# A change to a kernel

A Trainium2 kernel in Tile for eight cores. Each change is traced through the code before it is run; then its result is given, and at the end why.

## The inputs

From the reference program:

~~~python
D_MODEL = 2048
BATCH = 1
SEQ = 1024
DEPTH = 2
GRID_W = 64
CTX_LEN = 256
HEAD_DIM = 128
HALF_DIM = HEAD_DIM // 2
AXIS_FREQS = HEAD_DIM // 4
ROPE_THETA = 10000.0
N_HEADS_A = 8
N_KV_A = 2
N_HEADS_B = 8
N_KV_B = 2
G_A = N_HEADS_A // N_KV_A
G_B = N_HEADS_B // N_KV_B
Q_BLOCK = 128
WINDOW = 128
BAND = Q_BLOCK + 2 * WINDOW
ATTN_SCALE = HEAD_DIM ** -0.5
NEG_INF = -1e30
Q_W = (N_HEADS_A + N_HEADS_B) * HEAD_DIM
KV_A_W = N_KV_A * HEAD_DIM
KV_B_W = N_KV_B * HEAD_DIM
KV_W = 2 * KV_A_W + 2 * KV_B_W
ATTN_WIDTH = Q_W
EVEN_IN = Q_W + KV_W + ATTN_WIDTH
POOL_WIDTH = D_MODEL
POOL_SIZES = (2, 4, 8, 16)
N_POOL_GROUPS = len(POOL_SIZES)
POOL_GROUP = POOL_WIDTH // N_POOL_GROUPS
ODD_IN = 2 * POOL_WIDTH
EPS = 1e-6
N_EVEN = (DEPTH + 1) // 2
N_ODD = DEPTH // 2
kernel_name = 'hybrid_dit_gqa_window_pool_prefix'
_drawn_inputs = setup_float32
def setup_float32(seed: int = 0) -> dict:
    key = jax.random.key(0)
    ks = jax.random.split(key, 24)
    f32 = jnp.float32
    def nrm(k, shape, s):
        return jax.random.normal(k, shape, f32) * s
    return {
        'x': nrm(ks[0], (BATCH, SEQ, D_MODEL), 1.0),
        'c': nrm(ks[1], (BATCH, D_MODEL), 1.0),
        'ctx': nrm(ks[2], (BATCH, CTX_LEN, D_MODEL), 1.0),
        'c_ctx': nrm(ks[3], (D_MODEL,), 1.0),
        'ev_mod_w': nrm(ks[4], (N_EVEN, D_MODEL, 3 * D_MODEL), 0.5 * D_MODEL ** -0.5),
        'ev_mod_b': nrm(ks[5], (N_EVEN, 3 * D_MODEL), 0.02),
        'ev_pre_g': 1.0 + nrm(ks[6], (N_EVEN, D_MODEL), 0.05),
        'ev_post_g': 1.0 + nrm(ks[7], (N_EVEN, D_MODEL), 0.05),
        'ev_w_in': nrm(ks[8], (N_EVEN, D_MODEL, EVEN_IN), D_MODEL ** -0.5),
        'ev_q_norm': 1.0 + nrm(ks[9], (N_EVEN, HEAD_DIM), 0.05),
        'ev_k_norm': 1.0 + nrm(ks[10], (N_EVEN, HEAD_DIM), 0.05),
        'ev_sink': nrm(ks[11], (N_EVEN, N_HEADS_B), 0.5),
        'ev_w_out': nrm(ks[12], (N_EVEN, ATTN_WIDTH, D_MODEL), ATTN_WIDTH ** -0.5),
        'od_mod_w': nrm(ks[13], (N_ODD, D_MODEL, 3 * D_MODEL), 0.5 * D_MODEL ** -0.5),
        'od_mod_b': nrm(ks[14], (N_ODD, 3 * D_MODEL), 0.02),
        'od_pre_g': 1.0 + nrm(ks[15], (N_ODD, D_MODEL), 0.05),
        'od_post_g': 1.0 + nrm(ks[16], (N_ODD, D_MODEL), 0.05),
        'od_w_in': nrm(ks[17], (N_ODD, D_MODEL, ODD_IN), D_MODEL ** -0.5),
        'od_pool_w': nrm(ks[18], (N_ODD, N_POOL_GROUPS, POOL_GROUP, POOL_GROUP), POOL_GROUP ** -0.5),
        'od_pool_scale': 1.0 + nrm(ks[19], (N_ODD, POOL_WIDTH), 0.1),
        'od_w_out': nrm(ks[20], (N_ODD, POOL_WIDTH, D_MODEL), POOL_WIDTH ** -0.5),
    }
def setup_float32(seed=0):
    import zlib
    import numpy as np
    out = dict(_drawn_inputs(seed))
    spreads = {}
    factors = {'ev_pre_g': 3.188,
     'ev_post_g': 3.586,
     'ev_q_norm': 8.0,
     'ev_k_norm': 8.0,
     'ev_sink': 64.0,
     'od_mod_b': 2.739,
     'od_pre_g': 2.758,
     'od_post_g': 3.972}
    for name, (base, spread) in spreads.items():
        noise = np.random.default_rng([zlib.crc32(name.encode()), seed]).standard_normal(out[name].shape)
        drawn = base * np.exp(spread * noise) if base else spread * noise
        out[name] = __import__('jax').numpy.asarray(drawn.astype(out[name].dtype))
    for name, factor in factors.items():
        out[name] = (out[name] * factor).astype(out[name].dtype)
    return out
def setup_inputs():
    return {k: jnp.asarray(v).astype(jnp.bfloat16) for k, v in setup_float32(0).items()}
~~~

## The kernel

This version passes the check below. Parts that the changes do not touch are left out, as marked.

~~~python
from contextlib import ExitStack
import numpy as np
import ml_dtypes
from concourse import bass, mybir
from concourse.libnrt import (
    PhysicalAddress,
    get_dma_mask_from_physical,
    logical_to_physical_core_id,
)
F32 = mybir.dt.float32
F16 = mybir.dt.float16
BF = mybir.dt.bfloat16
ACTF = mybir.ActivationFunctionType
ALU = mybir.AluOpType
AX = mybir.AxisListType
POOL = mybir.EngineType.Pool
SP = mybir.EngineType.SP
EPS = 1e-6
SCALE = 128.0 ** -0.5
D = 2048
KT = 16
PACE = 3
PE, ACT, DVE = mybir.EngineType.PE, mybir.EngineType.Activation, mybir.EngineType.DVE
DEP = mybir.DependencyInfo(mybir.DependencyClass.Sync, mybir.DependencyReason.DATA)
def input_shard_spec():
    rows = ("core_a", "core_b")
    return {
        "x": (None, rows, None),
        "ctx": (None, rows, None),
        "ev_sink": (None, "hbm"),
        "od_pool_w": (None, "hbm", None, None),
        "od_pool_scale": (None, "hbm"),
        "od_w_out": (None, "hbm", None),
    }
# ... lines 35 to 47 left out
def _mask_consts():
    m = np.zeros((8, 128, 2, 256), np.float32)
    for pid in range(8):
        j, c = pid // 2, pid % 2
        blk = [2 * j, 2 * j + 1]
        for r in range(2):
            q = blk[r] * 128 + np.arange(128)
            outer = blk[r] + (1 if r else -1)
            for s, kb in enumerate((outer, blk[1 - r])):
                k = kb * 128 + np.arange(128)
# ... lines 58 to 71 left out
            def band(t_in):
                inside = (t_in[:, None] >= lo[None]) & (t_in[:, None] < hi[None])
                return inside / (hi - lo)[None] - (t_in[:, None] == t_out[None])
# ... lines 75 to 78 left out
def _peer(arm, r):
    src = int(arm) % 128
    dst = logical_to_physical_core_id(arm.logical - arm.logical % 8 + r, arm.node_id_4)
    pa = PhysicalAddress.from_phys(dst)
    return pa.rid, pa.pnc, get_dma_mask_from_physical(src, dst)
def _take(mask, n, taken=0):
    free = [e for e in range(16) if mask >> e & 1 and not taken >> e & 1]
    assert len(free) >= n, (mask, n, taken)
    return sum(1 << e for e in free[:n])
def kernel(tc, ins, outs):
# ... lines 89 to 100 left out
    fin = nc.dram_tensor("fin_gather", [1024, D], BF)
    g_row = nc.dram_tensor("g_row", [8, 256], F16)
    es = ExitStack()
    with es:
        order = ExitStack()
        def manual(*engines):
            order.close()
            order.enter_context(tc.manual_schedule(engines={SP, *engines}))
# ... lines 109 to 112 left out
        wk = es.enter_context(tc.sbuf_pool(name="wk", bufs=2))
        sm = es.enter_context(tc.sbuf_pool(name="sm", bufs=3))
        m1g = sb.tile([32, 256], F32, name="m1g")
        m2g = sb.tile([32, 256], F32, name="m2g")
        kvx = sb.tile([128, 2, 4, 640], F16, name="kvx")
        kx, vx = kvx[:, 0], kvx[:, 1]
        ro = [sb.tile([128, D], F16, name=f"ro{r}") for r in range(2)]
        halo = sb.tile([16, 1024], F16, name="halo")
# ... lines 121 to 127 left out
        x1 = [sb.tile([128, D], F16, name=f"x1_{r}") for r in range(2)]
        hh = sb.tile([128, 2, KT * 128], F16, name="hh")
        po = sb.tile([128, D], F16, name="po")
        gpg = sb.tile([128, D], F16, name="gpg")
        def send(dst, src, sem, rid, pnc, mask_, local=None):
            cc.remote_dma(dst, src, remote_sem=sem, pid=pnc, routing_id=rid, dma_engine_mask=mask_, local_sem=local)
        e1 = ExitStack()
        ep = e1.enter_context(tc.sbuf_pool(name="ep", bufs=1))
        hT = ep.tile([128, KT, 320], F16, name="hT")
        e2 = ExitStack()
        kp = e2.enter_context(tc.sbuf_pool(name="kp", bufs=1, reuse_waits="tile"))
        tkc, tks, tqc, tqs = (kp.tile([128, 2, 2, 128], F32, name=n) for n in ("tkc", "tks", "tqc", "tqs"))
        e0 = ExitStack()
        e0p = e0.enter_context(tc.sbuf_pool(name="e0p", bufs=1))
        def wtile(shape=(128, KT, 512)):
            return wp.tile(list(shape), BF, name="w", tag="w")
        def const(name, src, shape, dt, eng=pool):
            t = cst.tile(shape, dt, name=name)
            eng.dma_start(out=t[:], in_=src)
            return t
        xb = [sb.tile([128, D], BF, name=f"xb{r}") for r in range(2)]
        cv = cst.tile([128, 2, KT], BF, name="cv")
# ... lines 150 to 154 left out
        pg = cst.tile([40, 128], BF, name="pg")
# ... lines 156 to 159 left out
        snk = cst.tile([1, 4], BF, name="snk")
        postb = cst.tile([32, 256], BF, name="postb")
# ... lines 162 to 164 left out
        mb = cst.tile([1, 2, 3, 256], BF, name="mb")
# ... lines 166 to 180 left out
        nhalf = cst.tile([128, 8], F32, name="nhalf")
# ... lines 182 to 185 left out
        ones = cst.tile([1, 128], BF, name="ones")
        dve.memset(ones[:], 1.0)
        def rstd_of(ssq, n, width):
            ms = sm.tile([128, 8], F32, name="ms", tag="ms")
            dve.tensor_scalar(ms[:, :width], ssq, 1.0 / n, EPS, ALU.mult, ALU.add)
            rs = sm.tile([128, 8], F32, name="rs", tag="rs")
            pool.tensor_tensor(rs[:, :width], ms[:, :width], nhalf[:, :width], ALU.pow)
            return rs
        e3 = ExitStack()
        mmp = e3.enter_context(tc.psum_pool(name="mm1", bufs=5))
        tpp = e3.enter_context(tc.psum_pool(name="tp1", bufs=3))
        def mm():
            return mmp.tile([128, 512], F32, name="mm", tag="mm")
        def tp(dt=F16):
            return tpp.tile([128, 2048 // mybir.dt.size(dt)], dt, name="tp", tag="mm")
        cs = cst.tile([128, KT, 64], F16, name="cs")
        dve.memset(cs[:], 0.0)
        th = sm.tile([128, 2, KT], F32, name="th", tag="th")
        sl = sm.tile([128, 2, KT], F32, name="sl", tag="sl")
        xT = e0p.tile([128, KT, 320], F16, name="xT")
        ssx = cst.tile([128, 4], F32, name="ssx")
        dve.memset(ssx[:], 1.0)
        gm = mm()
        warm = mm()
        def heat(n):
            for _ in range(n):
                pe.matmul(warm[:], po[:, 0:128], hot, start=True, stop=True)
        def gemv(ks):
            for k in ks:
                for g in range(4):
                    v, third = g // 2, g % 2
                    pe.matmul(gm[32 * g:32 * g + 32, 0:256], cs[:, k, 32 * v:32 * v + 32], wm1[:, k, third * 256:(third + 1) * 256],
                              start=False, stop=(k == KT - 1), tile_position=(0, 32 * g))
        def flip(xh, rows, r):
            for k0 in range(0, KT, 8):
                t = tp()
                tv = t[:].rearrange("p (k r) -> p k r", k=8)
                for k in range(8):
                    pe.transpose(tv[:, k, :rows], xh[:rows, (k0 + k) * 128:(k0 + k + 1) * 128], i16[:rows, :rows])
                e = act.copy if (k0 == 0 or r == 1) else dve.tensor_copy
                e(xT[:, k0:k0 + 8, r * 128:r * 128 + rows], tv[:, :, :rows])
        def square(src, rows, cols, acc, eng):
            if eng is act:
                act.activation(x1[0][:rows, cols], src[:rows, cols], ACTF.Square, accum_out=acc)
            else:
                dve.scalar_tensor_tensor(x1[1][:rows, cols], src[:rows, cols], 1.0, src[:rows, cols], ALU.mult, ALU.mult,
                                         accum_out=acc)
# ... lines 233 to 236 left out
        for g in range(4):
            pe.matmul(gm[32 * g:32 * g + 32, 0:256], ones[0:1, 0:32], mb[0:1, 0, g % 2, :], start=True, stop=False, tile_position=(0, 32 * g))
        square(xb[0], 128, slice(0, 1024), ssx[:, 0:1], act)
        square(xb[0], 128, slice(1024, D), ssx[:, 1:2], dve)
# ... lines 241 to 248 left out
        pgT = cst.tile([128, 40], F32, name="pgT")
        dve.tensor_copy(pgT[:], pgt[:, 0:40])
        psh = cst.tile([128, 8], F32, name="psh")
# ... lines 252 to 256 left out
        m1 = wk.tile([128, 256], F32, name="m1", tag="jd", bufs=1)
        act.copy(m1[:], gm[:, 0:256])
        gate16 = cst.tile([1, 8], F16, name="gate16")
        mark = cst.tile([1, 8], F32, name="mark")
# ... lines 261 to 271 left out
        def load(dst, src, pace=PACE):
            paced.append(sp.dma_start(out=dst, in_=src))
            if len(paced) > pace:
                tc.add_manual_dep(paced[-1].ins, paced[-1 - pace].ins.name, DEP, reason="pace")
        def load_part(t, w, base, stride, hs=range(4)):
            for h in hs:
                load(t[:, h * 4:(h + 1) * 4, :],
                     w[0, :, bass.ds(cc_ * stride + base, 512)].rearrange(
                         "(k p) n -> p k n", p=128)[:, h * 4:(h + 1) * 4, :])
            return t
        def load_cols(w, base, stride):
            return load_part(wtile(), w, base, stride)
# ... lines 284 to 287 left out
        rope = wk.tile([128, 2, 2, 128], F32, name="rope", tag="jd", bufs=1)
        pool.dma_start(out=rope[:], in_=c_rope[bass.ds(ppid, 1), :, :, :, :].rearrange("o p r s n -> p (o r) s n"))
        load_part(wqa, win, 0, 512, range(1, 4))
        tc.add_manual_dep(paced[-3].ins, sent.ins.name, DEP, reason="sends first")
        cx = wk.tile([128, D], BF, name="cx", tag="jk", bufs=1)
# ... lines 293 to 301 left out
        mask = cst.tile([128, 2, 256], BF, name="mask")
        sp.dma_start(out=mask[:], in_=c_mask[bass.ds(pid, 1), :, :, :].rearrange("o p r n -> p (o r) n"))
        wza = wtile()
        load_part(wza, win, 3072, 512, range(0, 3))
        def load_rows(src):
            t = wtile((128, 4, D))
            for k in range(4):
                load(t[:, k, :], src.rearrange("(k p) n -> p k n", p=128)[:, k, :])
            return t
# ... lines 311 to 314 left out
        shT = cst.tile([128, 2, 16], F32, name="shT")
        scT = cst.tile([128, 2, 16], F32, name="scT")
# ... lines 317 to 322 left out
        def q_mm(br, r, q=None, ks=range(KT)):
            w = (wqa, wqb)[br]
            q = mm() if q is None else q
            for k in ks:
                pe.matmul(q[:], hT[:, k, r * 128:(r + 1) * 128], w[:, k, :], start=(k == 0), stop=(k == KT - 1))
            return q
        def h_row(k, r, eng):
            rows = slice(r * 128, (r + 1) * 128)
            if eng is act:
                act.activation(hT[:, k, rows], xT[:, k, rows], ACTF.Identity, scale=scT[:, 0, k:k + 1], bias=shT[:, 0, k:k + 1])
            else:
                dve.tensor_scalar(hT[:, k, rows], xT[:, k, rows], scT[:, 0, k:k + 1], shT[:, 0, k:k + 1], ALU.mult, ALU.add)
        for k in range(KT):
            h_row(k, 0, dve)
        qa = [mm() for _ in range(2)]
        q_mm(0, 0, qa[0], range(0, 8))
        flip(hh[:, 1, :], 128, 1)
        q_mm(0, 0, qa[0], range(8, KT))
        for k in range(KT):
            h_row(k, 1, dve if k % 2 else act)
        q_mm(0, 1, qa[1])
        ssc = cst.tile([64, 1], F32, name="ssc")
        square(cx, 64, slice(0, D), ssc[:], act)
        msc = cst.tile([64, 2], F32, name="msc")
# ... lines 347 to 355 left out
        dve.tensor_scalar(hh[0:64, 0, :], cx[0:64, :], msc[:, 1:2], None, ALU.mult)
        kvp = [mm() for _ in range(3)]
        def kv_mm(r, ks):
            for k in ks:
                if r < 2:
                    pe.matmul(kvp[r][:], hT[:, k, r * 128:(r + 1) * 128], wkv[:, k, :], start=(k == 0), stop=(k == KT - 1))
                    continue
                for br in range(2):
                    pe.matmul(kvp[2][64 * br:64 * br + 64, 0:256], hT[:, k, 256:320], wkv[:, k, br * 256:(br + 1) * 256],
                              start=(k == 0), stop=(k == KT - 1), tile_position=(0, 64 * br))
        for k in range(12):
            kv_mm(0, (k,))
            kv_mm(1, (k,))
            if k == 7:
                flip(hh[:, 0, :], 64, 2)
                for kk in range(KT):
                    dve.tensor_scalar(hT[:, kk, 256:320], xT[:, kk, 256:320], scT[:, 1, kk:kk + 1], shT[:, 1, kk:kk + 1], ALU.mult, ALU.add)
        e0.close()
        kw = e2.enter_context(tc.sbuf_pool(name="kw", bufs=2, reuse_waits="tile"))
# ... lines 375 to 377 left out
        qT = sb.tile([128, 2, 2, 4, 128], F16, name="qT")
        rsq = sb.tile([128, 2, 4], F32, name="rsq")
        def k_rope(r):
            kv = kvp[r]
            rk = sm.tile([128, 2], F32, name="rk", tag="rk")
            dve.memset(rk[:], 1.0)
            jk = wk.tile([128, D], BF, name="jk", tag="jk", bufs=1)
            ssq = sm.tile([128, 1], F32, name="ssq", tag="ssq")
            act.activation(jk[:, 0:128], kv[:, 0:128], ACTF.Square, accum_out=ssq[:])
            ms = sm.tile([128, 8], F32, name="ms", tag="ms")
# ... lines 388 to 390 left out
            t1 = kw.tile([128, 4, 128], F16, name="t1", tag="t1")
            t2 = kw.tile([128, 4, 128], F16, name="t2", tag="t2")
# ... lines 393 to 398 left out
            rot = kw.tile([128, 4, 128], F16, name="rot", tag="rot")
            dve.tensor_tensor(rot[:, 0:2, :], t1[:, 0:2, :], rk[:].unsqueeze(2).to_broadcast([128, 2, 128]), ALU.mult)
            return rot
        def k_ctx():
            kv = kvp[2]
            act.copy(vx[:, 0, 384:512], kv[:, 128:256])
            jk = wk.tile([128, D], BF, name="jk", tag="jk", bufs=1)
            ssq = sm.tile([128, 1], F32, name="ssq", tag="ssq")
            act.activation(jk[0:64, 0:128], kv[0:64, 0:128], ACTF.Square, accum_out=ssq[0:64, :])
            ms = sm.tile([128, 8], F32, name="ms", tag="ms")
            rs = sm.tile([128, 8], F32, name="rs", tag="rs")
            dve.tensor_scalar(ms[0:64, 0:1], ssq[0:64, :], 1.0 / 128, EPS, ALU.mult, ALU.add)
            pool.tensor_tensor(rs[0:64, 0:1], ms[0:64, 0:1], nhalf[0:64, 0:1], ALU.pow)
            rot = wk.tile([128, 128], F16, name="dg", tag="dg")
# ... lines 413 to 415 left out
        def q_rope(q, br, r):
            qv = q[:].rearrange("p (h n) -> p h n", h=4)
            if br == 0:
                jk = wk.tile([128, D], BF, name="jk", tag="jk", bufs=1)
                ssq4 = sm.tile([128, 4], F32, name="ssq4", tag="ssq4")
                for h in range(4):
                    act.activation(jk[:, h * 128:(h + 1) * 128], qv[:, h, :], ACTF.Square, accum_out=ssq4[:, h:h + 1])
                ms = sm.tile([128, 8], F32, name="ms", tag="ms")
                dve.tensor_scalar(ms[:, 0:4], ssq4[:], 1.0 / 128, EPS, ALU.mult, ALU.add)
                pool.tensor_tensor(rsq[:, r, :], ms[:, 0:4], nhalf[:, 0:4], ALU.pow)
            t1 = kw.tile([128, 4, 128], F16, name="t1", tag="t1")
            t2 = kw.tile([128, 4, 128], F16, name="t2", tag="t2")
# ... lines 428 to 431 left out
            rot = kw.tile([128, 4, 128], F16, name="rot", tag="rotq")
            dve.tensor_tensor(rot[:], t1[:], t2[:], ALU.add)
            return rot
        def q_flip(rot, br, r):
            t = tp()
            for h in range(4):
                pe.transpose(t[:, h * 128:(h + 1) * 128], rot[:, h, :], i16[:])
            act.copy(qT[:, br, r, :, :], t[:, 0:512].rearrange("p (h n) -> p h n", h=4))
        zs = sb.tile([128, 8, 256], F16, name="zs")
        def z_mm(z, blocks, x):
            for col, w, h in blocks:
                for k in range(KT):
                    pe.matmul(z[:, col * 128:(col + 1) * 128], w[:, k, h * 128:(h + 1) * 128], x(k),
                              start=(k == 0), stop=(k == KT - 1))
        def z_act(z, n):
            t = wk.tile([128, 512], F16, name="tz", tag="tz")
            act.activation(t[:, 0:n], z[:, 0:n], ACTF.Tanh, scale=0.5)
            return t
        def z_out(t, z, n, dst):
            dve.scalar_tensor_tensor(dst, t[:, 0:n].rearrange("p (b q) -> p b q", q=128), 1.0,
                                     z[:, 0:n].rearrange("p (b q) -> p b q", q=128), ALU.add, ALU.mult)
# ... lines 453 to 455 left out
        def exchange(kind, sem, local=None):
            for arm in tc.SwitchCoreId([POOL], n=128):
                me = arm.logical % 8
                j, c = me // 2, me % 2
                taken = 0
                for jj in sorted((x for x in range(4) if x != j), key=lambda x: x // 2 == j // 2):
                    rid, pnc, m = _peer(arm, 2 * jj + c)
                    m = _take(m, 8 if jj // 2 == j // 2 else 4, taken)
                    taken |= m
                    lo, hi = {1: (128, 640), 2: (128, 512), 3: (0, 512)}[(jj - j) % 4]
                    send(kvx[:, kind, (j - jj) % 4, lo:hi], kvx[:, kind, 0, lo:hi], sem, rid, pnc, m, local)
                if local is not None:
                    cc.wait_inc(local, 16, acquire_for_writing=[kvx[:, kind, 0, :]])
            cc.wait_inc(sem, 16, acquire=[kvx[:, kind, 1:4, :]], expected_ns=5000)
        exchange(1, s_v, s_l[2])
        qb = [mm()]
        q_mm(1, 0, qb[0])
        ktp = tp()
# ... lines 474 to 483 left out
        sent = pool.memset(mark[0:1, 0:1], 0.0)
        load_part(wza, win, 3072, 512, range(3, 4))
        tc.add_manual_dep(paced[-1].ins, sent.ins.name, DEP, reason="sends first")
        wzb = load_cols(win, 4096, 512)
# ... lines 488 to 491 left out
            tv = t[:].rearrange("p k (g n) -> p k g n", g=2)
            for g, (nm, third) in enumerate(pair):
                for h in range(2):
                    load(tv[:, h * 8:(h + 1) * 8, g, :],
                         ins[nm][0, :, bass.ds(pid * 256 + third * 2048, 256)].rearrange(
                             "(p k) n -> p k n", p=128)[:, h * 8:(h + 1) * 8, :])
            wm2.append(tv)
        sp.dma_start(out=postb[0::4, :], in_=ins["ev_post_g"][0, :].rearrange("(r n) -> r n", r=8))
        sp.dma_start(out=postb[3::4, :], in_=ins["od_post_g"][0, :].rearrange("(r n) -> r n", r=8))
        manual(PE, ACT, DVE)
        q_flip(rots[0], 0, 0)
        q_flip(rots[1], 0, 1)
        rot = q_rope(qb[0], 1, 0)
        q = q_mm(1, 1)
        q_flip(rot, 1, 0)
        rot = q_rope(q, 1, 1)
        z = tpp.tile([128, 512], F32, name="z0", tag="mm")
        for ks in (range(12), range(12, KT)):
            if ks[0]:
                q_flip(rot, 1, 1)
            for h in range(4):
                for k in ks:
                    pe.matmul(z[:, h * 128:(h + 1) * 128], wza[:, k, h * 128:(h + 1) * 128], hT[:, k, 0:128],
                              start=(h + k == 0), stop=(k == KT - 1 and h == 3))
        z_out(z_act(z, 512), z, 512, zs[:, 0:4, 0:128])
        rvc = sb.tile([128, 2, 256], F16, name="rvc")
        rav = vx.rearrange("p (b q) n -> p b q n", q=2)
        for br in range(2):
            for q in range(2):
                d = pool.tensor_copy(rvc[64 * q:64 * q + 64, :, br * 128:(br + 1) * 128], rav[64 * br:64 * br + 64, :, q, 384:512])
                tc.add_manual_dep(d.ins, sent.ins.name, DEP, reason="after the mark")
        e3.close()
        e2.close()
        e4 = ExitStack()
        sap = e4.enter_context(tc.psum_pool(name="sa_", bufs=1, reuse_waits="tile"))
        sbp = e4.enter_context(tc.psum_pool(name="sb_", bufs=1, reuse_waits="tile"))
        mmp = tpp = e4.enter_context(tc.psum_pool(name="mma", bufs=3, reuse_waits="tile"))
        ap_ = e4.enter_context(tc.sbuf_pool(name="att", bufs=2, reuse_waits="tile"))
        def outer(t, r):
            return t[:, 1, 0:128] if r else t[:, 3, 512:640]
        def scores_a(r, h):
            S = sap.tile([128, 1536], F32, name="SA", tag="SA")
            q = qT[:, 0, r, h, :]
            for jj in range(2):
                pe.matmul(S[:, jj * 512:(jj + 1) * 512], q,
                          kx[:, 2 * jj:2 * jj + 2, 128:384],
                          start=True, stop=True)
            pe.matmul(S[:, 1024:1280], q, kx[:, :, 384:448], start=True, stop=True)
            return S
        def scores_b(r, h):
            S = sbp.tile([128, 1024], F32, name="SB", tag="SB")
            q = qT[:, 1, r, h, :]
            pe.matmul(S[:, 0:256], ibf[:], mask[:, r, :], start=True, stop=False)
            pe.matmul(S[:, 0:128], q, outer(kx, r), start=False, stop=False)
            pe.matmul(S[:, 128:256], q, kx[:, 0, (1 - r) * 512:(1 - r) * 512 + 128], start=False, stop=True)
            pe.matmul(S[:, 256:512], q, kx[:, :, 448:512], start=True, stop=True)
            pe.matmul(S[:, 512:640], q, kx[:, 0, r * 512:r * 512 + 128], start=True, stop=True)
            pe.matmul(S[:, 640:641], ones[:], snk[0:1, h:h + 1], start=True, stop=True)
            return S
        def neg_max(S, scale=None):
            nm = sm.tile([128, 1], F32, name="nm", tag="nm")
            dve.tensor_reduce(nm[:], S, AX.X, ALU.max, negate=True)
            if scale is not None:
                dve.tensor_tensor(nm[:], nm[:], scale, ALU.mult)
            return nm
        def exp(S, nm, n, tag, scale=1.0):
            sm_ = sm.tile([128, 1], F32, name="sum", tag="sum")
            P = ap_.tile([128, n], F16, name="P", tag=tag)
            act.activation(P[:], S, ACTF.Exp, bias=nm[:, 0:1], scale=scale, accum_out=sm_[:])
            return P, sm_
        def normalise(P, sm_, n):
            ri = sm.tile([128, 1], F32, name="ri", tag="ri")
            dve.reciprocal(ri[:], sm_[:])
            dve.tensor_scalar(P[:, 0:n], P[:, 0:n], ri[:, 0:1], None, ALU.mult)
        def pv(r, PT):
            vA = [vx[:, b // 2, (b % 2) * 128 + 128:(b % 2) * 128 + 256] for b in range(8)] + [rvc[:, b, 0:128] for b in range(2)]
            own = [vx[:, 0, x * 512:x * 512 + 128] for x in range(2)]
            vB = [outer(vx, r), own[1 - r], rvc[:, 0, 128:256], rvc[:, 1, 128:256], own[r]]
            o = mm()
            for base, vs in ((0, vA), (10, vB)):
                col = slice(0, 128) if base == 0 else slice(128, 256)
                for b, v in enumerate(vs):
                    pe.matmul(o[:, col], v, PT[:, base + b, :], start=(b == 0), stop=(b == len(vs) - 1))
            return o
        def out_mm(src, w, r, n, ks=(0, 4, 1, 5, 2, 6, 3, 7), p=None, first=True, last=True):
            p = mm() if p is None else p
            for k in ks:
                pe.matmul(p[:], src[:, k, r * 128:(r + 1) * 128], w[k // 4][:, k % 4, n * 512:(n + 1) * 512], start=(first and k == ks[0]), stop=(last and k == ks[-1]))
            return p
        def swap(i, r, src, cols=slice(0, D)):
            sem = s_o[i]
            for arm in tc.SwitchCoreId([POOL], n=128):
                rid, pnc, m = _peer(arm, (arm.logical % 8) ^ 1)
                send(ro[r][:, cols], src[:, cols], sem, rid, pnc, m)
            cc.wait_inc(sem, 16, acquire=[ro[r][:, cols]], expected_ns=3000)
        def gemv2():
            gm = mm()
            for k in range(KT):
                for g in range(4):
                    pe.matmul(gm[32 * g:32 * g + 32, 0:256], cs[:, k, 0:32], wm2[g // 2][:, k, g % 2, :],
                              start=(k == 0), stop=False, tile_position=(0, 32 * g))
            for g in range(4):
                i, third = ((0, 2), (1, 0), (1, 1), (1, 2))[g]
                pe.matmul(gm[32 * g:32 * g + 32, 0:256], ones[0:1, 0:32], mb[0:1, i, third, :],
                          start=False, stop=True, tile_position=(0, 32 * g))
            m2 = ap_.tile([128, 256], F32, name="m2", tag="m2", bufs=1)
            act.copy(m2[:], gm[:, 0:256])
            i3 = cc.remote_dma_broadcast_einops(m2g[:], m2[0::32, :], remote_sem=s_m2, repeat="R p c -> S (R p) c")
            cc.wait_inc(s_m2, i3, acquire=[m2g[:]], expected_ns=3000)
        sh1 = cst.tile([128, 16], F32, name="sh1")
        sc1 = cst.tile([128, 16], F32, name="sc1")
        gp = sb.tile([32, 256], F16, name="gp")
        def gate_rows(i):
            for r2 in range(0, 8, 2):
                t = mm()
                for q in range(2):
                    row = (r2 + q) * 4 + 3 * i
                    pe.matmul(t[:, q * 256:(q + 1) * 256], i16[0:32, row:row + 1].to_broadcast([32, 128]), gp[:], start=True, stop=True)
                (act.copy if r2 % 4 else dve.tensor_copy)(gpg[:, r2 * 256:(r2 + 2) * 256], t[:])
        def modulation2():
            mt = mm()
            mtv = mt[:, 0:64].rearrange("p (b r g) -> p b r g", b=2, g=4)
            for b in range(2):
                pe.transpose(mt[:, b * 32:(b + 1) * 32], m2g[:, b * 128:(b + 1) * 128], i32[:])
            dve.tensor_copy(sh1[:].rearrange("p (r b) -> p b r", b=2), mtv[:, :, :, 1])
            dve.scalar_tensor_tensor(
                sc1[:].rearrange("p (r b) -> p b r", b=2), mtv[:, :, :, 2], 1.0,
                pgT[:, 16:32].rearrange("p (r b) -> p b r", b=2), ALU.add, ALU.mult)
            dve.tensor_tensor(gp[:], m2g[:], postb[:], ALU.mult)
            sp.dma_start(out=g_row[:, :], in_=gp[3::4, :])
        def sum_squares(x, n, acc, eng):
            if eng is act:
                jk = wk.tile([128, D], BF, name="jk", tag="jk", bufs=1)
                act.activation(jk[:, 0:n], x, ACTF.Square, accum_out=acc)
            else:
                jd = wk.tile([128, 1024], BF, name="jd", tag="jd", bufs=1)
                dve.scalar_tensor_tensor(jd[:, 0:n], x, 1.0, x, ALU.mult, ALU.mult, accum_out=acc)
        def chain_add(r, src, n=2):
            for i in range(n):
                c = slice(i * D // n, (i + 1) * D // n)
                dve.tensor_tensor(x1[r][:, c], src[:, c], ro[r][:, c], ALU.add)
        def chain_squares(r, n=2):
            ssq = sm.tile([128, 4], F32, name="ssqo", tag="ssqo")
            for i in range(n):
                sum_squares(x1[r][:, i * D // n:(i + 1) * D // n], D // n, ssq[:, i:i + 1], (act, dve)[i % 2])
            dve.reduce_sum(ssq[:, 0:1], ssq[:, 0:n], AX.X)
            return rstd_of(ssq[:, 0:1], D, 1)
        def chain_gate(r, rs, n=2):
            x, w = x1[r], D // n
            ssq = sm.tile([128, 4], F32, name="ssqo", tag="ssqo")
            for i in range(n):
                c = slice(i * w, (i + 1) * w)
                dve.tensor_tensor(x[:, c], x[:, c], gpg[:, c], ALU.mult)
                dve.tensor_scalar(x[:, c], x[:, c], rs[:, 0:1], None, ALU.mult)
                dve.tensor_tensor(x[:, c], x[:, c], xb[r][:, c], ALU.add)
                jk = wk.tile([128, D], BF, name="jk", tag="jk", bufs=1)
                act.activation(jk[:, 0:w], x[:, c], ACTF.Square, accum_out=ssq[:, i:i + 1])
            dve.reduce_sum(ssq[:, 0:1], ssq[:, 0:n], AX.X)
            rs1 = rstd_of(ssq[:, 0:1], D, 1)
            dg = wk.tile([128, 128], F16, name="dg", tag="dg")
            dve.tensor_scalar(dg[:], i16[:], rs1[:, 0:1], None, ALU.mult)
            return dg
        hv = hh[:].rearrange("p r (k n) -> p r k n", k=KT)
        def flip2(r, dg):
            for k0 in range(0, KT, 4):
                t = mm()
                for k in range(4):
                    pe.matmul(t[:, k * 128:(k + 1) * 128], x1[r][:, (k0 + k) * 128:(k0 + k + 1) * 128], dg[:], start=True, stop=True)
                for k in range(4):
                    kk = k0 + k
                    if k0 % 8:
                        act.activation(hv[:, r, kk, :], t[:, k * 128:(k + 1) * 128], ACTF.Identity,
                                       scale=sc1[:, kk:kk + 1], bias=sh1[:, kk:kk + 1])
                    else:
                        dve.tensor_scalar(hv[:, r, kk, :], t[:, k * 128:(k + 1) * 128], sc1[:, kk:kk + 1], sh1[:, kk:kk + 1], ALU.mult, ALU.add)
        heads = [(r, h) for r in range(2) for h in range(4)]
        zjobs = [(0, 1, 0), (1, 0, 0), (1, 0, 2), (1, 1, 0), (1, 1, 2), None, None, None]
        cur = last = None
        def finish(last):
            o, r, h = last
            o16 = ap_.tile([128, 2, 128], F16, name="o16", tag="o16")
            act.mul(o16[:], o[:, 0:256].rearrange("p (b n) -> p b n", b=2), 0.5)
            v = zs[:, h::4, r * 128:(r + 1) * 128]
            return lambda: dve.tensor_tensor(v, v, o16[:], ALU.mult)
        def po_n(n):
            (act.copy if n % 2 else dve.tensor_copy)(po[:, n * 512:(n + 1) * 512], out_mm(zs, wo, 0, n)[:])
        for i in range(-1, 8):
            more = i + 1 < 8
            times_y = None
            if more:
                r, h = heads[i + 1]
                SA = scores_a(r, h)
                SB = scores_b(r, h)
                if last is not None:
                    times_y = finish(last)
                nA = neg_max(SA[:, 0:1280], rsq[:, r, h:h + 1])
            elif last is not None:
                finish(last)()
            if cur is not None:
                PT = ap_.tile([128, 15, 128], F16, name="PT", tag="PT")
                t = tp()
                for b in range(8):
                    pe.transpose(t[:, b * 128:(b + 1) * 128], cur[0][:, b * 128:(b + 1) * 128], i16[:])
                act.copy(PT[:, 0:8, :], t[:].rearrange("p (b n) -> p b n", b=8))
            if more:
                PA, sA = exp(SA[:, 0:1280], nA, 1280, "PA", rsq[:, r, h:h + 1])
                nB = neg_max(SB[:, 0:641])
                if times_y is not None:
                    times_y()
                zjob = zjobs[i + 1]
                if zjob is not None:
                    zbr, zr, h0 = zjob
                    z, wz = mm(), (wza, wzb)[zbr]
                    hx = lambda k: hT[:, k, zr * 128:(zr + 1) * 128]
                    z_mm(z, [(0, wz, h0)], hx)
                    if i == -1:
                        z_mm(z, [(2, wza, 2), (3, wza, 3)], hx)
                elif i == 5:
                    po_n(2)
                elif i == 6:
                    gemv2()
                    sent = pool.memset(mark[0:1, 1:2], 0.0)
                    wi = ins["od_w_in"]
                    wu = [load_part(wtile(), wi, 0, 1024, range(0, 1))]
                    tc.add_manual_dep(paced[-1].ins, sent.ins.name, DEP, reason="sends first")
                    load_part(wu[0], wi, 0, 1024, range(1, 4))
                    wu.append(load_cols(wi, 512, 1024))
                    wz1 = [load_cols(wi, 2048 + g * 512, 1024) for g in range(2)]
            if i == 7:
                modulation2()
            if cur is not None:
                t = tp()
                for b in range(2):
                    pe.transpose(t[:, b * 128:(b + 1) * 128], cur[0][:, (8 + b) * 128:(9 + b) * 128], i16[:])
                for b in range(5):
                    pe.transpose(t[:, (2 + b) * 128:(3 + b) * 128], cur[1][:, b * 128:(b + 1) * 128], i16[:])
                dve.tensor_copy(PT[:, 8:15, :], t[:, 0:896].rearrange("p (b n) -> p b n", b=7))
            if more:
                normalise(PA, sA, 1280)
                PB, sB = exp(SB[:, 0:641], nB, 641, "PB")
                if zjob is not None:
                    z_mm(z, [(1, wz, h0 + 1)], hx)
                    nz = 512 if i == -1 else 256
                    zt = z_act(z, nz)
                normalise(PB, sB, 640)
                if zjob is not None:
                    z0 = h0 + 4 * zbr
                    z_out(zt, z, nz, zs[:, z0:z0 + nz // 128, zr * 128:(zr + 1) * 128])
            if i == 7:
                gate_rows(0)
                rs_e = chain_squares(0)
            if cur is not None:
                last = (pv(heads[i][0], PT), *heads[i])
            cur = (PA, PB) if more else None
            if i == 4:
                po_n(0)
                po_n(1)
            if i == 5:
                po_n(3)
                swap(0, 0, po)
            if i == 6:
                chain_add(0, po)
        finish(last)()
        e4.close()
        e1.close()
        lp = es.enter_context(tc.sbuf_pool(name="lp", bufs=1, reuse_waits="tile"))
        mmp = es.enter_context(tc.psum_pool(name="mm2", bufs=8, reuse_waits="tile"))
        u = lp.tile([128, 2, 1024], F16, name="u", tag="u")
        zs1 = lp.tile([128, 8, 256], F16, name="zs1")
        def u_block(r, g):
            p = mm()
            for k in range(KT):
                pe.matmul(p[:], hv[:, r, k, :], wu[g][:, k, :], start=(k == 0), stop=(k == KT - 1))
            (act.copy if g else dve.tensor_copy)(u[:, r, g * 512:(g + 1) * 512], p[:])
        def z_blocks(r, g, z, hs):
            z_mm(z, [(h, wz1[g], h) for h in hs], lambda k: hv[:, r, k, :])
            if hs[-1] == 3:
                t = z_act(z, 512)
                zp = wk.tile([128, 512], F16, name="zp", tag="jd", bufs=1)
                for d in range(4):
                    act.activation(zp[:, d * 128:(d + 1) * 128], z[:, d * 128:(d + 1) * 128], ACTF.Identity, scale=psh[:, g * 4 + d:g * 4 + d + 1])
                z_out(t, zp, 512, zs1[:, g * 4:g * 4 + 4, r * 128:(r + 1) * 128])
        def z_half(r, g, h0):
            z = mm()
            z_mm(z, [(h - h0, wz1[g], h) for h in (h0, h0 + 1)], lambda k: hv[:, r, k, :])
            t = z_act(z, 256)
            zp = wk.tile([128, 512], F16, name="zp", tag="jd", bufs=1)
            for d in range(2):
                act.activation(zp[:, d * 128:(d + 1) * 128], z[:, d * 128:(d + 1) * 128], ACTF.Identity, scale=psh[:, g * 4 + h0 + d:g * 4 + h0 + d + 1])
            z_out(t, zp, 256, zs1[:, g * 4 + h0:g * 4 + h0 + 2, r * 128:(r + 1) * 128])
        p3 = [out_mm(zs, wo, 1, n) for n in range(3)]
        dg_e = chain_gate(0, rs_e)
        act.copy(po[:, 0:512], p3[0][:])
        dve.tensor_copy(po[:, 512:1024], p3[1][:])
        act.copy(po[:, 1024:1536], p3[2][:])
        po_3 = out_mm(zs, wo, 1, 3, (0, 4, 1, 5), last=False)
        flip2(0, dg_e)
        out_mm(zs, wo, 1, 3, (2, 6, 3, 7), po_3, first=False)
        act.copy(po[:, 1536:2048], po_3[:])
        swap(1, 1, po)
        sp.dma_start(out=gate16[0:1, 0:1], in_=ro[1][0:1, 0:1])
        bt = lp.tile([128, 2, 2, 256], F16, name="bt")
        sp.dma_start(out=bt[:], in_=c_bt[bass.ds(pid, 1), :, :, :, :].rearrange("o p g r n -> p (o g) r n"))
        bth = lp.tile([16, 2, 256], F16, name="bth")
        sp.dma_start(out=bth[:], in_=c_bth[bass.ds(pid, 1), :, :, :].rearrange("o p g n -> p (o g) n"))
        plw = lp.tile([128, 2, 4, 512], BF, name="plw")
        for g in range(2):
            load(plw[:, g, :, :], ins["od_pool_w"][0, g, :, :].rearrange("(k p) n -> p k n", p=128))
        wo1 = [load_rows(ins["od_w_out"][0, br * 512:(br + 1) * 512, :]) for br in range(2)]
        u_block(0, 0)
        chain_add(1, po)
        rs_o = chain_squares(1)
        u_block(0, 1)
        dg_o = chain_gate(1, rs_o)
        z_blocks(0, 0, mm(), range(4))
        z = mm()
        z_blocks(0, 1, z, range(0, 2))
        flip2(1, dg_o)
        z_blocks(0, 1, z, range(2, 4))
        u_block(1, 0)
        u_block(1, 1)
# ... lines 813 to 823 left out
        for cb in range(0, 8, 2):
            g = cb // 4
            p = mm()
            for q in range(2):
                cols = slice((cb + q) * 128, (cb + q + 1) * 128)
                for r, n0, n in ((0, 0, 128), (1, 128, 128), (0, 128, 8), (1, 120, 8)):
                    pe.matmul(p[:, q * 256 + n0:q * 256 + n0 + n], u[:, r, cols], bt[:, g, r, n0:n0 + n], start=(n0 + q == 0), stop=False)
            pools.append(p)
        z10 = mm()
        z_blocks(1, 0, z10, range(0, 3))
        for cb in range(0, 8, 2):
            g, p = cb // 4, pools[cb // 2]
            for q in range(2):
                cols = slice((cb + q) * 128, (cb + q + 1) * 128)
                for n0 in (0, 248):
                    pe.matmul(p[:, q * 256 + n0:q * 256 + n0 + 8], halo[:, cols], bth[:, g, n0:n0 + 8], start=False, stop=(q == 1 and n0 > 0))
            (act.copy if cb % 4 else dve.tensor_copy)(plT[:, cb:cb + 2, :], p[:].rearrange("p (q n) -> p q n", q=2))
        po1 = [lp.tile([128, D], F16, name=f"po1_{r}") for r in range(2)]
        y1 = zs
        def mix(r, g):
            rows = slice(r * 128, (r + 1) * 128)
            p = mm()
            for dd in range(4):
                for k in range(4):
                    pe.matmul(p[:, dd * 128:(dd + 1) * 128], plw[:, g, k, dd * 128:(dd + 1) * 128], plT[:, g * 4 + k, rows],
                              start=(k == 0), stop=(k == 3))
            dve.tensor_tensor(y1[:, g * 4:g * 4 + 4, rows], p[:].rearrange("p (d n) -> p d n", d=4), zs1[:, g * 4:g * 4 + 4, rows], ALU.mult)
        dpid = dve.partition_id()
        dc = (dpid % 2) * 1024
        apid = act.partition_id()
        ac = (apid % 2) * 1024
        def add_squares(r, i, ssq, eng):
            g, c = po1[r], cols[i]
            dve.tensor_tensor(g[:, c], g[:, c], ro[r][:, c], ALU.add)
            sum_squares(g[:, c], 512, ssq[:, i:i + 1], eng)
        def gated(r, lo, n):
            c = slice(lo, lo + n)
            dve.tensor_tensor(ro[r][:, c], po1[r][:, c], gpg[:, c], ALU.mult)
        def rms(ssq):
            dve.reduce_sum(ssq[:, 0:1], ssq[:, 0:4], AX.X)
            return rstd_of(ssq[:, 0:1], D, 1)
        def x2_piece(r, lo, n, rs):
            dve.scalar_tensor_tensor(x2[r][:, lo:lo + n], ro[r][:, bass.ds(dc + lo, n)], rs[:, 0:1], x1[r][:, bass.ds(dc + lo, n)],
                                     ALU.mult, ALU.add)
        def give(r, lo, n, near, far, local=None):
            for arm in tc.SwitchCoreId([POOL], n=128):
                me = arm.logical % 8
                j, c = me // 2, me % 2
                if me == 0:
                    continue
                rid, pnc, m = _peer(arm, 0)
                piece = x2[r][:, lo:lo + n]
                send(fin[r * 512 + j * 128:r * 512 + (j + 1) * 128, c * 1024 + lo:c * 1024 + lo + n], piece,
                     near if j < 2 else far, rid, pnc, _take(m, 8), local)
                if local is not None:
                    cc.wait_inc(local, 8, acquire_for_writing=[piece])
        def store(r, lo, n, wait, parts, after=None):
            for arm in tc.SwitchCoreId([POOL, SP], n=128):
                if arm.logical % 8:
                    continue
                f = fin[r * 512:(r + 1) * 512, :].rearrange("(j p) (c n) -> j p c n", p=128, c=2)
                o = out[0, :, :].rearrange("(j r p) (c n) -> r j p c n", r=2, p=128, c=2)[r]
                if wait is not None:
                    cc.wait_inc(wait[0], wait[1], acquire=[f[wait[2], :, :, lo:lo + n]])
                for part in parts:
                    if part is None:
                        d = sp.dma_start(out=o[0, :, 0, lo:lo + n], in_=x2[r][:, lo:lo + n])
                    else:
                        js, c = part
                        d = sp.dma_start(out=o[js, :, c, lo:lo + n], in_=f[js, :, c, lo:lo + n])
                    if after is not None:
                        tc.add_manual_dep(d.ins, after.ins.name, DEP, reason="sends first")
        x2 = [lp.tile([128, D // 2], BF, name=f"x2_{r}", tag=("u", "x2")[r]) for r in range(2)]
        ssf = [sm.tile([128, 4], F32, name="ssf", tag="ssf") for _ in range(2)]
        cols = [slice(n * 512, (n + 1) * 512) for n in range(4)]
        halves = [slice(0, 1024), slice(1024, D)]
        def out_n(r, n, evac):
            p = out_mm(y1, wo1, r, n, range(8))
            if evac is not None:
                evac(po1[r][:, cols[n]], p[:])
            return p
        manual(PE, ACT, DVE, POOL)
        z_blocks(1, 0, z10, range(3, 4))
        mix(0, 0)
        mix(0, 1)
        out_n(0, 0, dve.tensor_copy)
        out_n(0, 1, act.copy)
        swap(2, 0, po1[0], halves[0])
        out_n(0, 2, dve.tensor_copy)
        out_n(0, 3, act.copy)
        swap(3, 0, po1[0], halves[1])
        add_squares(0, 0, ssf[0], act)
        add_squares(0, 1, ssf[0], act)
        gated(0, 0, 1024)
        z_half(1, 1, 0)
        z_half(1, 1, 2)
        add_squares(0, 2, ssf[0], act)
        add_squares(0, 3, ssf[0], dve)
        rs = rms(ssf[0])
        gated(0, 1024, 1024)
        mix(1, 0)
        mix(1, 1)
        x2_piece(0, 0, 1024, rs)
        give(0, 0, 1024, s_f[0], s_f[0])
        store(0, 0, 1024, None, [None])
        out_n(1, 0, act.copy)
        out_n(1, 1, act.copy)
        out_n(1, 2, act.copy)
        store(0, 0, 1024, (s_f[0], 56, slice(0, 4)), [(slice(0, 2), 1)])
        swap(4, 1, po1[1], slice(0, 1536))
        m4 = pool.memset(mark[0:1, 5:6], 0.0)
        store(0, 0, 1024, None, [(slice(2, 4), 1)], m4)
        for q in range(2):
            c = slice(1536 + q * 256, 1792 + q * 256)
            p = mm()
            for k in range(8):
                pe.matmul(p[:, 0:256], y1[:, k, 128:256], wo1[k // 4][:, k % 4, c], start=(k == 0), stop=(k == 7))
            (dve.tensor_copy if q else act.copy)(po1[1][:, c], p[:, 0:256])
        swap(5, 1, po1[1], slice(1536, D))
        m5 = pool.memset(mark[0:1, 6:7], 0.0)
        store(0, 0, 1024, None, [(slice(1, 4), 0)], m5)
        for i in range(3):
            add_squares(1, i, ssf[1], act)
        gated(1, 0, 1536)
        add_squares(1, 3, ssf[1], dve)
        rs = rms(ssf[1])
        gated(1, 1536, 512)
        t = wk.tile([128, 512], F16, name="tz", tag="tz")
# ... lines 952 to 964 left out
~~~

## The check

Each version is built for the chip and then run in the instruction-level simulator with its race detector on. The run must end, and the outputs must be finite and agree with the reference within bounds. A version can fail by a data race, a semaphore race, a deadlock, NaN or inf, wrong values, a read of memory that it has not written, or a refusal by the build. The simulator fills memory that was never written with NaN and refuses most reads of bytes that still belong to an earlier tile. Tile gives a tile its slot at its first write; tiles of one tag take their slots in the order in which the code first writes them, while other ready work may be reordered; a deadlock over slots is found when the kernel is built.

## Change 1, to the kernel above

~~~diff
--- before.py
+++ after.py
@@ -514,6 +514,9 @@
                     pe.matmul(z[:, h * 128:(h + 1) * 128], wza[:, k, h * 128:(h + 1) * 128], hT[:, k, 0:128],
                               start=(h + k == 0), stop=(k == KT - 1 and h == 3))
         z_out(z_act(z, 512), z, 512, zs[:, 0:4, 0:128])
+        z = tpp.tile([128, 512], F32, name="z0", tag="mm")
+        z_mm(z, [(h, wza, h) for h in range(2)], lambda k: hT[:, k, 128:256])
+        z_out(z_act(z, 256), z, 256, zs[:, 0:2, 128:256])
         rvc = sb.tile([128, 2, 256], F16, name="rvc")
         rav = vx.rearrange("p (b q) n -> p b q n", q=2)
         for br in range(2):
@@ -665,7 +668,7 @@
                     else:
                         dve.tensor_scalar(hv[:, r, kk, :], t[:, k * 128:(k + 1) * 128], sc1[:, kk:kk + 1], sh1[:, kk:kk + 1], ALU.mult, ALU.add)
         heads = [(r, h) for r in range(2) for h in range(4)]
-        zjobs = [(0, 1, 0), (1, 0, 0), (1, 0, 2), (1, 1, 0), (1, 1, 2), None, None, None]
+        zjobs = [(0, 1, 2), (1, 0, 0), (1, 0, 2), (1, 1, 0), (1, 1, 2), None, None, None]
         cur = last = None
         def finish(last):
             o, r, h = last
@@ -704,8 +707,6 @@
                     z, wz = mm(), (wza, wzb)[zbr]
                     hx = lambda k: hT[:, k, zr * 128:(zr + 1) * 128]
                     z_mm(z, [(0, wz, h0)], hx)
-                    if i == -1:
-                        z_mm(z, [(2, wza, 2), (3, wza, 3)], hx)
                 elif i == 5:
                     po_n(2)
                 elif i == 6:
@@ -731,12 +732,13 @@
                 PB, sB = exp(SB[:, 0:641], nB, 641, "PB")
                 if zjob is not None:
                     z_mm(z, [(1, wz, h0 + 1)], hx)
-                    nz = 512 if i == -1 else 256
-                    zt = z_act(z, nz)
+                    zt = z_act(z, 256)
+                elif i == 4:
+                    po_n(0)
                 normalise(PB, sB, 640)
                 if zjob is not None:
                     z0 = h0 + 4 * zbr
-                    z_out(zt, z, nz, zs[:, z0:z0 + nz // 128, zr * 128:(zr + 1) * 128])
+                    z_out(zt, z, 256, zs[:, z0:z0 + 2, zr * 128:(zr + 1) * 128])
             if i == 7:
                 gate_rows(0)
                 rs_e = chain_squares(0)
@@ -744,7 +746,6 @@
                 last = (pv(heads[i][0], PT), *heads[i])
             cur = (PA, PB) if more else None
             if i == 4:
-                po_n(0)
                 po_n(1)
             if i == 5:
                 po_n(3)
@@ -763,14 +764,17 @@
             for k in range(KT):
                 pe.matmul(p[:], hv[:, r, k, :], wu[g][:, k, :], start=(k == 0), stop=(k == KT - 1))
             (act.copy if g else dve.tensor_copy)(u[:, r, g * 512:(g + 1) * 512], p[:])
-        def z_blocks(r, g, z, hs):
+        def z_blocks(r, g, z, hs, now=True):
             z_mm(z, [(h, wz1[g], h) for h in hs], lambda k: hv[:, r, k, :])
             if hs[-1] == 3:
                 t = z_act(z, 512)
                 zp = wk.tile([128, 512], F16, name="zp", tag="jd", bufs=1)
                 for d in range(4):
                     act.activation(zp[:, d * 128:(d + 1) * 128], z[:, d * 128:(d + 1) * 128], ACTF.Identity, scale=psh[:, g * 4 + d:g * 4 + d + 1])
-                z_out(t, zp, 512, zs1[:, g * 4:g * 4 + 4, r * 128:(r + 1) * 128])
+                fin_z = lambda: z_out(t, zp, 512, zs1[:, g * 4:g * 4 + 4, r * 128:(r + 1) * 128])
+                if not now:
+                    return fin_z
+                fin_z()
         def z_half(r, g, h0):
             z = mm()
             z_mm(z, [(h - h0, wz1[g], h) for h in (h0, h0 + 1)], lambda k: hv[:, r, k, :])
@@ -778,7 +782,7 @@
             zp = wk.tile([128, 512], F16, name="zp", tag="jd", bufs=1)
             for d in range(2):
                 act.activation(zp[:, d * 128:(d + 1) * 128], z[:, d * 128:(d + 1) * 128], ACTF.Identity, scale=psh[:, g * 4 + h0 + d:g * 4 + h0 + d + 1])
-            z_out(t, zp, 256, zs1[:, g * 4 + h0:g * 4 + h0 + 2, r * 128:(r + 1) * 128])
+            return lambda: z_out(t, zp, 256, zs1[:, g * 4 + h0:g * 4 + h0 + 2, r * 128:(r + 1) * 128])
         p3 = [out_mm(zs, wo, 1, n) for n in range(3)]
         dg_e = chain_gate(0, rs_e)
         act.copy(po[:, 0:512], p3[0][:])
@@ -903,9 +907,10 @@
                 evac(po1[r][:, cols[n]], p[:])
             return p
         manual(PE, ACT, DVE, POOL)
-        z_blocks(1, 0, z10, range(3, 4))
+        z_rest = z_blocks(1, 0, z10, range(3, 4), now=False)
         mix(0, 0)
         mix(0, 1)
+        z_rest()
         out_n(0, 0, dve.tensor_copy)
         out_n(0, 1, act.copy)
         swap(2, 0, po1[0], halves[0])
@@ -915,14 +920,15 @@
         add_squares(0, 0, ssf[0], act)
         add_squares(0, 1, ssf[0], act)
         gated(0, 0, 1024)
-        z_half(1, 1, 0)
-        z_half(1, 1, 2)
+        z_half(1, 1, 0)()
+        z_rest = z_half(1, 1, 2)
         add_squares(0, 2, ssf[0], act)
-        add_squares(0, 3, ssf[0], dve)
+        add_squares(0, 3, ssf[0], act)
+        z_rest()
+        mix(1, 0)
+        mix(1, 1)
         rs = rms(ssf[0])
         gated(0, 1024, 1024)
-        mix(1, 0)
-        mix(1, 1)
         x2_piece(0, 0, 1024, rs)
         give(0, 0, 1024, s_f[0], s_f[0])
         store(0, 0, 1024, None, [None])
~~~

### Trace

1. Hunks in order.
 - (a) A new PSUM tile `z` in `tpp` (`tag="mm"`, 3 slots) is filled from `wza` and `hT[:, k, 128:256]` and goes to `zs[:, 0:2, 128:256]`.
 - (b) `zjobs[0]` becomes `(0, 1, 2)`.
 - (c) The extra z_mm at `i == -1` goes.
 - (d) `nz` becomes 256 everywhere, and `po_n(0)` moves into an `elif i == 4` before `normalise(PB...)`.
 - (e) The old `po_n(0)` at the end of i=4 goes.
 - (f) `z_blocks` gets `now`, and `z_half` returns its `z_out` as a lambda.
 - (g) In the tail, `z_rest` runs after `mix(0, 1)`. The second half's `z_out` runs after the squares, the fourth square moves to ACT, and `mix(1, *)` goes before `rms`.

2. Hunk (a), contents. `z_mm(z, [(h, wza, h) for h in range(2)], ...)` runs h=0, k=0..15 into columns 0..127 with start at k=0, then h=1 into columns 128..255. Does the second start spoil the first block? The Trainium skill's PSUM page says that `first_mm` clears has_written bits and keeps data. Block 0 has finished accumulating by then, and matmuls complete in program order, so its sums stand. `z_act(z, 256)` and `z_out(..., 256, ...)` read only columns 0..255, all written. The target `zs[:, 0:2, 128:256]` is [128,2,128], which matches `(b q)` with b=2. No never-written byte is read.

3. Hunk (a), operands. `hT` rows 128..255 were written by `h_row(k, 1, ...)`. `wza` parts 0..2 load first, and part 3 comes from `load_part(wza, win, 3072, 512, range(3, 4))`, printed above this block. The preceding z0 already runs k=12..15 of `wza`. Both operands are in place.

4. Hunk (a), slots. First writes in the `tpp` ring are: q_flip 0, q_flip 1, q_flip(1,0), z0, q_flip(1,1), new z. Three slots mean that the new z can take the slot of q_flip(1,0). Its reader is an `act.copy` that stands earlier in ACT's order and needs only its own transposes. Even if a z0 slot is awaited, z0's readers `z_act` and `z_out` are issued before the new tile. Nothing later holds a slot, so there is no cycle. The `tz` tile has 2 buffers; the second t takes the other one. `e3.close()` follows, and the next PSUM pools carry `reuse_waits="tile"`.

5. Hunks (b) to (d), coverage of row block 1, branch 0. At i=-1, `(0, 1, 2)` gives wz=wza, zr=1, h0=2. The first z_mm writes column block 0 from head 2, and the second `[(1, wz, h0 + 1)]` writes block 1 from head 3. `z0 = 2 + 0`, so the destination is `zs[:, 2:4, 128:256]`. With step 2 this gives heads 0..3 each once. A middle trip, i=1: `(1, 0, 2)` goes to zs 6:8, columns 0..127, as before. Last job, i=3: `(1, 1, 2)` goes to zs 6:8, columns 128..255. Does `nz` survive anywhere? The only printed uses are replaced. `hx` is called within its own trip, so the zr it captures is right.

6. When is the block written by (a) first used? `finish` for head (1,0) is made at i=5, long after. It multiplies `zs[:, 0::4, 128:256]` in place, and the DVE order has the `z_out` first. The value is right.

7. Hunk (d), data of the earlier `po_n(0)`. At i=4, heads[5] is being prepared and `last` is heads[3]=(0,3). `times_y = finish(last)` is made and `times_y()` runs before the zjob. zjobs[5] is None, so the second test takes `elif i == 4`. `out_mm(zs, wo, 0, 0)` reads all eight k of row block 0. Heads (0,0), (0,1), (0,2), (0,3) were multiplied in at i=1, 2, 3, 4. Branch 1's z for row 0 came at i=0 and i=1, before their multiplications at i=1..4. All final: the result is the same number as after `pv`.

8. Hunk (d), slots. `mma` has 3 buffers for both tp and mm. At i=4 the order is t1 (8 transposes), t2 (7 transposes), p of po_n(0), o of pv, p of po_n(1). Entering, o of head 3 is live until `act.mul` in `finish`, which is first on ACT.
 - t1 and t2 take the two other slots, and p takes head 3's.
 - o takes t1's slot after `act.copy(PT[:, 0:8...])`; po_n(1) takes t2's slot after the DVE copy into PT.
 Would DVE's copy of p block something PE needs? DVE's order is the PT copy, normalise PA, copy of p, normalise PB. The copy waits on matmuls that wait on `times_y`, earlier on DVE. No loop forms. At i=-1 only z is live in that ring.

9. `wo` readiness. Where its load gets its slot is in left-out lines. The last printed weight job is at i=3, and nothing between the new and the old place of `po_n(0)` releases a weight tile, so the load's wait cannot depend on the moved stretch. `po` is sent by `swap(0, 0, po)` only at i=5, after all four pieces, so the message is unchanged.

10. Hunk (f)/(g), delayed z of (1,0). `z_blocks(1, 0, z10, range(3, 4), now=False)` has hs[-1]=3. ACT writes t (`tz`) and zp (`jd`, bufs=1), and DVE's reading is postponed over `mix(0, 0)` and `mix(0, 1)`. Does either mix claim a `jd` or `tz` tile? `mix` takes only `mm()`; its DVE step writes y1 rows 0..127 and reads zs1 rows 0..127. The deferred write is zs1 0:4, rows 128..255: disjoint, and first needed by `mix(1, 0)`. The earlier calls with range(0, 3), range(0, 2), range(2, 4) and range(4) keep `now=True`. The lambda holds t and zp local to that call.

11. Second half. `z_half(1, 1, 0)()` releases zp at once. `z_half(1, 1, 2)` makes another zp in the single `jd` slot: ACT's write waits for DVE's first `z_out`, already earlier in DVE's order. Now zp stays live until `z_rest()`. A `jd` tile asked for in between would wait on a read that DVE holds behind it. `add_squares(0, 3, ssf[0], dve)` would be such a request, but the diff makes it `act`, and `sum_squares` with act uses tag `jk`. `add_squares(0, 2, ...)` is also act. So the slot meets no competitor before `z_rest()`; the next `jd` is `add_squares(1, 3, ssf[1], dve)`, far later. The two t tiles fit `tz`'s 2 buffers.

12. The moved square: ACT reads `g[:, c]` in SBUF, writes jk and accumulates into `ssf[0][:, 3:4]`. `rms` reads columns 0..3 after four writers. ACT's order has no wait on `z_rest`, so DVE's z_rest cannot be starved.

13. `mix(1, 0)` and `mix(1, 1)` before `rms`: they need plT, plw and zs1 rows 128..255. Blocks 0..3 come from step 10, blocks 4..5 from `z_half(1, 1, 0)()`, blocks 6..7 from `z_rest()`, all earlier on DVE. They write y1 rows 128..255, while `out_n(0, n)` read rows 0..127. `mm2` has 8 slots, and each p is drained in the same order. Both printed callers of `z_half` invoke the returned lambda.

14. Remote side. `gated(0, 1024, 1024)` still follows the reads of ro[0] and swap 3's wait, and precedes `x2_piece` and `give`. Pool's sequence swap 2, swap 3, pow, give is the same, as are the counts 16 and 56. The order that protects ro[1] from swap 4 rests on swap 2 and 3 arrivals, whose sources still follow `chain_add(1, po)` on DVE. No semaphore gains or loses an increment.

15. Weighing. No fault was followed to an end. The riskiest new access is the long-lived zp in the one-slot `jd` tag across `add_squares(0, 3)`; the line `add_squares(0, 3, ssf[0], act)` closes it. The second riskiest, `po_n(0)` inside i=4, is closed by `times_y()` before it. The forecast is that the version passes.

Verdict before the run: it passes the check (chance of passing: 93 in 100).

### Result

The version passed the check.

## Why change 1 passed

A near version deadlocked:

~~~text
concourse.bass_interp.DeadlockException: Deadlock detected!
Tile jd_4217 (needed by I-4218, InstTensorScalarPtr from kernel.py::631) is waiting for a slot of tag 'jd' (without tag= or offset=, a tile's tag is its name) of pool 'wk' (bufs=1); all of that tag's slots are held by zp_4210.
If the tiles on a line above must be live at the same time, raise bufs= for their tag or give some of them another tag.
Core 0, ins I-4219, InstTensorScalarPtr from kernel.py::451 deadlocked waiting for instruction I-4218, InstTensorScalarPtr from kernel.py::631 to start in instruction I-4219
[cut]
~~~

From that version to this one:

~~~diff
--- before.py
+++ after.py
@@ -924,5 +924,5 @@
         z_rest = z_half(1, 1, 2)
         add_squares(0, 2, ssf[0], act)
-        add_squares(0, 3, ssf[0], dve)
+        add_squares(0, 3, ssf[0], act)
         z_rest()
         mix(1, 0)
~~~

The delicate place is the `zp` tile of `z_half(1, 1, 2)`. It sits in tag `jd` of pool `wk`, which has `bufs=1`. The change makes `z_half` return its `z_out` as a lambda, so `zp` stays held until `z_rest()`.

After `manual(PE, ACT, DVE, POOL)`, DVE keeps the order of the code. Any DVE instruction placed between `z_half(1, 1, 2)` and `z_rest()` that needs a `jd` slot would therefore wait for a read that stands behind it on its own queue.

`add_squares(0, 3, ssf[0], act)` keeps this right. In `sum_squares` the `act` branch takes tag `jk`; only the other branch takes `jd`.

The near version kept `dve` there, and its message shows the cycle. Tile `jd_4217`, needed by I-4218 (`InstTensorScalarPtr`), waits for a slot held by `zp_4210`. I-4219, at line 451, is the `scalar_tensor_tensor` of `z_out` (the note on left-out lines that follows `z_out` starts at 453), and it waits for I-4218 to start. One word in the call separates the two runs.

The rule, one slot per tag with `bufs=1`, comes from the code and the message. In the kernel before the change the `dve` square was safe, because `z_half` called `z_out` itself and freed `zp` first.

The other deferral, of `z10`, spans only `mix(0, 0)` and `mix(0, 1)`, which take no `jd` tile.

The trace in hindsight. The forecast was right. Step 11 decided it: it named the single `jd` slot, said that a `jd` tile asked for before `z_rest()` would wait on a read that DVE holds behind it, and pointed at the word `act` in `add_squares(0, 3, ssf[0], act)`. The near version's message shows exactly that cycle. Step 10 closes the same risk for `z10`.

Step 9 rested in part on left-out lines, since the load of `wo` and the slots of its pool are not printed; the passing run settles that doubt for the simulator, as it does the slot order of steps 4 and 8. Nothing was run on a chip.

To carry over. When a tile's last read is deferred past other work on an engine whose order is kept by hand, list every tile of the same tag first written in between; with `bufs=1`, one such write on the reader's own engine closes a cycle.
